# A change to a kernel

A Trainium2 kernel in raw Bass. Each change is traced through the code before it is run; then its result is given, and at the end why.

## The inputs

From the reference program:

~~~python
D_MODEL = 1024
BATCH = 1
SEQ = 512
DEPTH = 2
N_A_LAYERS = DEPTH // 2
N_B_LAYERS = DEPTH - N_A_LAYERS
CHUNK = 128
GMLP_WIDTH = 2 * D_MODEL
GMLP_GROUPS = 16
GMLP_GROUP_DIM = GMLP_WIDTH // GMLP_GROUPS
N_HEADS = 16
HEAD_DIM = D_MODEL // N_HEADS
Q_BLOCK = 128
FFN_HIDDEN = -(-8 * D_MODEL // (3 * 256)) * 256
EPS = 1e-6
DEPTH_2 = 1
D_PLE = 256
M_HEADS = 4
M_QK = 128
M_V = 256
M_WIDTH = M_HEADS * M_V
M_CHUNK = 64
CONV_W = 4
A_HEADS = 8
A_DH = 64
A_WIDTH = A_HEADS * A_DH
IDX_HEADS = 8
IDX_DH = 64
TOPK_MAX = 256
REL_BUCKETS = 32
REL_MAX_DIST = 128
D_MIX = M_WIDTH + A_WIDTH
PROJ_SIZES = [
    M_HEADS * M_QK,
    M_HEADS * M_QK,
    M_WIDTH,
    M_WIDTH,
    M_WIDTH,
    2 * M_HEADS,
    A_WIDTH,
    A_WIDTH,
    A_WIDTH,
    A_WIDTH,
    IDX_HEADS * IDX_DH,
    IDX_DH,
    IDX_HEADS,
]
PROJ_TOTAL = int(sum(PROJ_SIZES))
SPLIT_POINTS = [int(v) for v in np.cumsum(PROJ_SIZES)[:-1]]
_drawn_inputs = setup_inputs
def setup_inputs(seed=0):
    out = dict(first_inputs(seed))
    for name, value in second_inputs(seed + 1).items():
        if name != "x":
            out[name + "_2"] = value
    return out
def setup_inputs(seed=0):
    import zlib
    import numpy as np
    out = dict(_drawn_inputs(seed))
    spreads = {}
    factors = {'pre_mix_g': 2.991,
     'post_ffn_g': 2.735,
     'a_b_in': 8.0,
     'a_ln_g': 8.0,
     'a_ln_b': 48.082,
     'kv_ada_b': 7.92,
     'kv_norm_g': 3.852,
     'k_norm_g': 8.0,
     'b_q_norm_g': 6.575,
     'rel_bias_2': 3.218,
     'm_norm_2': 3.551}
    for name, (base, spread) in spreads.items():
        noise = np.random.default_rng([zlib.crc32(name.encode()), seed]).standard_normal(out[name].shape)
        drawn = base * np.exp(spread * noise) if base else spread * noise
        out[name] = __import__('jax').numpy.asarray(drawn.astype(out[name].dtype))
    for name, factor in factors.items():
        out[name] = (out[name] * factor).astype(out[name].dtype)
    return out
~~~

## The kernel

This version passes the check below. Parts that the changes do not touch are left out, as marked.

~~~python
from contextlib import ExitStack
import numpy as np
import concourse.bass as bass
from concourse import mybir
from concourse.alu_op_type import AluOpType as ALU
F32 = mybir.dt.float32
F32R = mybir.dt.float32r
ACT = mybir.ActivationFunctionType
ds = bass.ds
P = 128
T = 512
NB = T // P
D = 1024
DC = D // P
# ... lines 15 to 19 left out
MH, MQK, MV = 4, 128, 256
# ... lines 21 to 28 left out
KU = 4
RING = 4
REL_BUCKETS, REL_MAX_DIST = 32, 128
ADA_PE = ((0, 0), (0, 1), (1, 0))
ADA_DVE = ((2, 0), (2, 1), (1, 1), (3, 0), (3, 1))
# ... lines 34 to 39 stand in the diff
V_PART = 4
TAIL = 4
UROW = 640
REL_COPIES = 32
# ... lines 44 to 53 left out
class Stage:
    def __init__(self, name, iters, kchunks, reader, token_major=False, second=None, wide=False):
        self.name, self.iters, self.reader, self.token_major, self.wide = name, iters, reader, token_major, wide
        ku = KU // 2 if wide else KU
# ... lines 58 to 63 left out
STAGES = [
    Stage("mlp_v", 4, DC, "dve", True), Stage("mlp_u", 4, DC, "act"), Stage("mlp_out", 1, GC, "dve", True, wide=True),
    Stage("gu0", 11, DC, "dve"), Stage("down0", 1, FC, "dve", True, wide=True),
    Stage("k", 2, DC, "act"), Stage("v", 2, DC, "act", True), Stage("q", 2, DC, "act"),
    Stage("gate", 2, DC, "act"), Stage("fox_out", 1, DC, "dve", True, wide=True),
    Stage("gu1", 11, DC, "dve"), Stage("down1", 1, FC, "dve", True, wide=True),
# ... lines 70 to 84 left out
def build_program(nc, io):
    S = number_stages()
    ctx = ExitStack()
    with ctx:
        def sem(name):
            return ctx.enter_context(nc.semaphore(name))
# ... lines 91 to 98 left out
        K = 1024
# ... lines 100 to 107 left out
        ident = place("ident", [P, P])
        tri = place("tri", [P, P])
        tri_t = place("tri_t", [P, P])
        ones = place("ones", [P, P])
# ... lines 112 to 115 left out
        mod = place("mod", [P, 112])
# ... lines 117 to 119 left out
        scol = place("scol", [P, 8])
        bcol = place("bcol", [P, 8])
        c_act = place("c_act", [P, 8])
# ... lines 123 to 156 left out
        ada_first = place("ada_first", [P, 2, KU, ADA_HALF], at=ph)
        ada_next = place("ada_next", [P, 1 + len(ADA_DVE), KU, ADA_HALF], at=ph + 32 * K)
        ada_setup = place("ada_setup", [P, 3, ADA_HALF], at=ph + 82 * K)
        x_first = place("x_first", [P, DC, T], at=ph + 16 * K)
        ws_raw = place("ws_raw", [P, 16, P], at=ph)
        xs_mlp = place("xs_mlp", [P, NB, D], at=ph)
# ... lines 163 to 221 left out
        ms = ctx.enter_context(nc.psum_tensor("ms", [P, T], F32))
        ada_ps = ctx.enter_context(nc.psum_tensor("ada_ps", [P, T], F32))
        aux = ctx.enter_context(nc.psum_tensor("aux", [P, 2, T], F32))
        landed = [sem(f"w_landed{s}") for s in range(RING)]
        w_split_hi = sem("w_split_hi")
        w_split = sem("w_split")
        w_used = sem("w_used")
        acc_read = {"act": sem("acc_read_act"), "dve": sem("acc_read_dve")}
        ada_first_in = [sem(f"ada_first_in{s}") for s in range(len(ADA_PE))]
# ... lines 231 to 236 stand in the diff
        wf_in, fox_nd_out, xw_in, one_hot_in, rel_u_out, p_landed = (sem(n) for n in (
            "wf_in", "fox_nd_out", "xw_in", "one_hot_in", "rel_u_out", "p_landed"))
        stored, consts, par_t, par_ok, c_ok, xt_ps = (sem(n) for n in (
            "stored", "consts", "par_t", "par_ok", "c_ok", "xt_ps"))
        x_ready, ada_used, ada_ready, ada_sum, ada_col, sq_ready = (sem(n) for n in (
            "x_ready", "ada_used", "ada_ready", "ada_sum", "ada_col", "sq_ready"))
        sum_ready, std_ready, t_ready, h_hi, h_ready = (sem(n) for n in (
            "sum_ready", "std_ready", "t_ready", "h_hi", "h_ready"))
        sg_ready, a_hi, act_ready, ws_masked, wst_ps, wst_ready = (sem(n) for n in (
            "sg_ready", "a_hi", "act_ready", "ws_masked", "wst_ps", "wst_ready"))
        v_added, v_gelu, ln_moments, ln_std, v_norm, r_ps = (sem(n) for n in (
            "v_added", "v_gelu", "ln_moments", "ln_std", "v_norm", "r_ps"))
        r_read, mix_ps, mix_read, hsq_ready, hs_ps, hstd = (sem(n) for n in (
            "r_read", "mix_ps", "mix_read", "hsq_ready", "hs_ps", "hstd"))
        kq_ready, sw_zero, sw_split_hi, sw_split, f_ps, f_read = (sem(n) for n in (
            "kq_ready", "sw_zero", "sw_split_hi", "sw_split", "f_ps", "f_read"))
        ls_abs, ls_log, fox_d_ready, og_ps = (sem(n) for n in (
            "ls_abs", "ls_log", "fox_d_ready", "og_ps"))
        xw_ps, xw_read, iw_ps, ix_ps, ix_relu, ix_added = (sem(n) for n in (
            "xw_ps", "xw_read", "iw_ps", "ix_ps", "ix_relu", "ix_added"))
        xpad_zero, xpad_ready, conv_ready, conv_used, u_ps = (sem(n) for n in (
            "xpad_zero", "xpad_ready", "conv_ready", "conv_used", "u_ps"))
        y_ps = sem("y_ps")
        row_u_ready, dmask_ready, mz_ready, ogate_ready, fg_ready, em_ready = (sem(n) for n in (
            "row_u_ready", "dmask_ready", "mz_ready", "ogate_ready", "fg_ready", "em_ready"))
        mt_ps, mt_ready, mk_scaled, gb_ps, gb_ready, qk_ps = (sem(n) for n in (
            "mt_ps", "mt_ready", "mk_scaled", "gb_ps", "gb_ready", "qk_ps"))
        m_e_ready, m_s_ready, num_ps, r_ready, hm_sq, hm_ready = (sem(n) for n in (
            "m_e_ready", "m_s_ready", "num_ps", "r_ready", "hm_sq", "hm_ready"))
        hm_half = sem("hm_half")
        mix_t, p_t, bdiag_ready, gain_ps, out_ready, hm_std, hm_scaled, diag_ready, ada_first_ps, v_norm_act, ln_ready, gain_ready = (sem(n) for n in (
            "mix_t", "p_t", "bdiag_ready", "gain_ps", "out_ready", "hm_std", "hm_scaled", "diag_ready", "ada_first_ps", "v_norm_act", "ln_ready", "gain_ready"))
        for kind, a in (("fox", fx), ("dsa", dx)):
            a["rb_in"] = [sem(f"{kind}_rb_in{e}") for e in range(2)]
            for n in ("mb_ready", "s_ps", "lg_ready", "e_ready", "t_ps", "pt_act", "pt_dve", "o_ps", "o_read", "sum_read"):
                a[n] = sem(f"{kind}_{n}")
        fx.update(q=q_fox, k=k_fox, v=v_fox, pairs=NH // 2, toeplitz=False, rb_dmas=1, mb_free=None,
                  banks_free=((acc_read["act"], 2 + S["gate"].read0 + S["gate"].groups),))
# ... lines 275 to 295 left out
        def half_columns(w):
            def src(i, j, k0, nk, dst):
                return [(dst, w[k0 * P:(k0 + nk) * P, T * j:T * (j + 1)].rearrange("(k p) n -> p k n", p=P))]
            return src
        def columns(w, c0, step):
            def src(i, j, k0, nk, dst):
# ... lines 302 to 305 left out
        def gu_src(w):
            wv = w.rearrange("(k p) (a f) -> p k a f", p=P, a=2)
            def src(i, j, k0, nk, dst):
# ... lines 309 to 344 left out
        def ada_unit_home(s):
            return ada_first[:, s] if s < 2 else ada_next[:, 0]
        def ada_load(eng, n):
            wide, k = 2 + n // DC, n % DC
# ... lines 349 to 380 left out
        def bank(b):
            return acc[:, b // 2, b % 2, :]
        OUT_BANKS = [[bank(0), bank(1), bank(2), bank(3)], [aux[:, 0, :], aux[:, 1, :], ms[:], ada_ps[:]]]
        GAIN_BANKS = [(aux[:, 0, :], aux[:, 1, :])] * 2 + [(ms[:], ada_ps[:]), (aux[:, 0, :], aux[:, 1, :])]
        XB_BANKS = [(bank(0), aux[:, 0, :]), (bank(1), aux[:, 1, :]), (aux[:, 0, :], aux[:, 1, :]), (ms[:], ada_ps[:])]
        XT_BANKS = [ms[:], aux[:, 0, :], aux[:, 1, :], bank(2), bank(3)]
# ... lines 387 to 420 left out
        def attention_pool(pool, a, part):
            def body(i):
                for e in range(2):
# ... lines 424 to 429 left out
                    for b in range(NB):
                        lo = (NB - 1 - b) * P if a["toeplitz"] else 0
                        last = pool.tensor_tensor(a["mb"][:, e, OFF[b]:OFF[b] + WIDTH[b]], a["rb"][:, e, lo:lo + WIDTH[b]],
                                                  a["mask"][:, OFF[b]:OFF[b] + WIDTH[b]], ALU.add)
# ... lines 434 to 439 left out
        def attention_act(act, a):
# ... lines 441 to 450 left out
            def copy(h):
                act.wait_ge(a["o_ps"], h + 1)
                act.wait_ge(a["t_ps"], 3 * h + 8)
                act.activation(a["pT"][:, T:2 * T], T_BANKS[1][0], ACT.Copy).then_inc(a["pt_act"], 1)
# ... lines 455 to 465 left out
                copy(2 * i)
                exps(i, 3)
                exps(i, 4)
# ... lines 469 to 474 stand in the diff
            def scores(i, part):
                for b, e in S_PARTS[part]:
                    rows = slice(64 * e, 64 * e + 64)
# ... lines 478 to 480 left out
            def transposes(h):
                e = h % 2
                pe.wait_ge(a["e_ready"], 8 * (h // 2) + L_DONE[e])
                for n, (out, blocks) in enumerate(T_BANKS):
                    if n == 1:
                        pe.wait_ge(a["pt_act"], h + 1)
                    else:
                        pe.wait_ge(a["pt_dve"], 2 * h + 1 + n // 2)
# ... lines 489 to 491 left out
                    for s in blocks:
                        for b in range(s, NB):
                            last = pe.transpose(out[:, c:c + P], a["p"][:, e, OFF[b] + s * P:OFF[b] + (s + 1) * P], ident[:])
                            c += P
                    last.then_inc(a["t_ps"], 1)
            def values(h):
                pe.wait_ge(a["pt_act"], h + 2)
                pe.wait_ge(a["pt_dve"], 2 * h + 4)
                pe.wait_ge(a["o_read"], h + 2)
                for b in range(NB):
                    for s in range(b + 1):
                        c = PT_OFF[s] + (b - s) * P
                        last = pe.matmul(ms[:, b * 64:b * 64 + 64], a["pT"][:, c:c + P], a["v"][:, s, h * 64:h * 64 + 64],
                                         start=s == 0, stop=s == b)
                last.then_inc(a["o_ps"], 1)
            for s, value in a["banks_free"]:
# ... lines 508 to 513 stand in the diff
                values(2 * i - 2)
                transposes(2 * i - 1)
                scores(i, 1)
                values(2 * i - 1)
# ... lines 518 to 522 left out
        def attention_dve(dve, a, beside=lambda i: None):
            dve.nop().then_inc(a["lg_ready"], 8)
            dve.nop().then_inc(a["pt_dve"], 2)
            dve.nop().then_inc(a["o_read"], 2)
            dve.nop().then_inc(a["sum_read"], 2)
            def soft(i, part):
                for b, e in L_PARTS[part]:
# ... lines 530 to 535 left out
                    cols = slice(OFF[b], OFF[b] + WIDTH[b])
                    dve.tensor_tensor_reduce(a["p"][:, e, cols], S_BANKS[e][b], a["mb"][:, e, cols], -1.0, 3e38,
                                             ALU.add, ALU.min, negmax[:, e, b:b + 1]).then_inc(a["lg_ready"], 1)
            def copies(h, e):
                dve.wait_ge(a["o_ps"], h + 1)
                for n, s in ((0, 0), (2, 2)):
                    dve.wait_ge(a["t_ps"], 3 * h + 7 + n)
                    dve.tensor_copy(a["pT"][:, PT_OFF[s]:PT_OFF[s] + TW[s]], T_BANKS[n][0][:, 0:TW[s]]).then_inc(a["pt_dve"], 1)
                dve.reciprocal(rowinv[:, e, :], rowsum[:, e, :]).then_inc(a["sum_read"], 1)
                dve.drain()
            def outputs(h, e):
                dve.wait_ge(a["o_ps"], h + 2)
                dve.tensor_tensor(a["o"][:, :, ds(h * 64, 64)], ms[:, 0:NB * 64].rearrange("p (b d) -> p b d", b=NB),
# ... lines 549 to 597 left out
        def split_hi(act, st, i, j, units=slice(None)):
            for x, (_, nk) in list(enumerate(st.units[j]))[units]:
                s = slot_of(st, i, j, x)
                act.wait_ge(landed[s], landed_value(st, i, j, x))
                part = slice(0, KU if st.wide else nk)
                act.activation(w_hi[:, s, part, :], raw[:, s, part, :], ACT.Copy).then_inc(w_split_hi, 1)
        def split_lo(eng, st, i, j, units=slice(None)):
            for x, (_, nk) in list(enumerate(st.units[j]))[units]:
                s = slot_of(st, i, j, x)
                eng.wait_ge(w_split_hi, unit_no(st, i, j, x) + 1)
                part = slice(0, KU if st.wide else nk)
                eng.tensor_tensor(w_lo[:, s, part, :], raw[:, s, part, :], w_hi[:, s, part, :].bitcast(F32),
                                  ALU.subtract).then_inc(w_split, 1)
# ... lines 611 to 623 left out
        def _(sp):
            sp.dma_start(c_row[:], io["c"][0].rearrange("(k p) -> k p", p=P)).then_inc(c_in, 16)
            def ada_unit(dst, unit, landed_sem):
                wide, half = unit
# ... lines 628 to 646 left out
            sp.wait_ge(ada_setup_ready, 3)
# ... lines 648 to 654 left out
            def par(dst, src, s):
                sp.dma_start(dst, src).then_inc(s, 16)
# ... lines 657 to 723 left out
        def _(act):
# ... lines 725 to 727 left out
            def par(dst, src):
                act.dma_start(dst, src).then_inc(par_in, 16)
# ... lines 730 to 732 left out
            act.activation(c_act[:], aux[:, 0, 0:DC], ACT.Silu).then_inc(c_ok, 1)
# ... lines 734 to 769 left out
            def feature_block(name, b, col, shift, keep):
                c = CH[name] + 2 * b + 1
                src = XB_BANKS[b][1]
# ... lines 773 to 787 left out
            def scaled_block(n, b, dst):
                act.wait_ge(xinv_ready, NB // 2 * n + b - 1)
                act.activation(dst[:, b, :], x_tok[:, b, :], ACT.Copy, scale=small[:, 4 + b:5 + b]).then_inc(xn_act, 1)
            def output_stage(n, name, following, normed_name, from_unit, dst, col, shift=None, keep=False):
                st, nx = S[name], S[following]
                split_hi(act, st, 0, 0, slice(from_unit, None))
                split_hi(act, st, 0, 1, slice(0, 2))
                first_squares(n, st)
                split_hi(act, st, 0, 1, slice(2, None))
                act.activation(warm[:], eps[:], ACT.Sqrt)
                output_block(n, st, 0)
                residual_block(n, 0)
                output_block(n, st, 1)
                residual_block(n, 1)
                feature_block(normed_name, 0, col, shift, keep)
                split_hi(act, nx, 0, 0, slice(0, 1))
                feature_block(normed_name, 1, col, shift, keep)
                output_block(n, st, 2)
                split_hi(act, nx, 0, 0, slice(1, 2))
                output_block(n, st, 3)
                residual_block(n, 2)
                split_hi(act, nx, 0, 1, slice(0, 1))
                scaled_block(n, 2, dst)
                residual_block(n, 3)
                split_hi(act, nx, 0, 1, slice(1, 2))
                scaled_block(n, 3, dst)
                feature_block(normed_name, 2, col, shift, keep)
                feature_block(normed_name, 3, col, shift, keep)
            def squares_of_group(src, g):
                for b in range(NB):
                    act.activation(junk[:, b * COLS:(b + 1) * COLS], src[:, b, :], ACT.Square, accum_out=square_sum[:, g, b:b + 1])
# ... lines 819 to 824 left out
            def hi_chunks(name, n, hi, k0=0, free=None):
                for k in range(k0, k0 + n):
# ... lines 827 to 829 left out
                    act.wait_ge(t_ready, c + 1)
                    act.activation(hi[:, k, :], tmp[:, c % 4, :], ACT.Copy).then_inc(h_hi, 1)
            act.activation(warm[:], eps[:], ACT.Sqrt)
            act.wait_ge(x_landed, 16)
# ... lines 834 to 839 stand in the diff
                if k < 2:
                    split_hi(act, S["mlp_v"], 0, 0, slice(k, k + 1))
            hi_chunks("h0", DC, hh)
            def epi_v(st, i, j):
# ... lines 844 to 847 left out
            lead(act, "mlp_v", split_hi, epi_v, "mlp_u", unroll=True)
            split_hi(act, S["mlp_u"], 0, 1)
# ... lines 850 to 856 left out
            def epi_u(st, i, j):
# ... lines 858 to 861 left out
                    ins = act.activation(u[:, col:col + 1, :], sums(j)[:, m:m + 1, :], ACT.Gelu_apprx_tanh, bias=par_b[:, 88 + col:89 + col])
                ins.then_inc(acc_read["act"], 1)
                if g:
                    hi_chunks("y", 2, y_hi, 2 * (g - 1))
# ... lines 866 to 873 stand in the diff
                act.activation(tmp[:, j, :], sums(j)[:, 0, :], ACT.Silu).then_inc(sg_ready, 1)
            lead(act, "gu0", split_hi, gu_epilogue, "down0", started=True)
            output_stage(1, "down0", "k", "hkv", 2, xs_down, scol, mod[:, 48:56], True)
            def head_norm_epilogue(dst, c0):
                def epi(st, i, j):
# ... lines 879 to 885 left out
                    act.activation(dst[:, t:t + 2, :], sums(j), ACT.Copy).then_inc(acc_read["act"], 1)
# ... lines 887 to 889 left out
            def head_deviation(c):
                for m in range(2):
# ... lines 892 to 894 left out
                    act.activation(tmp[:, m, :], aux[:, m, :], ACT.Sqrt, bias=eps[:], scale=1.0 / DH).then_inc(hstd, 1)
            lead(act, "k", split_hi, head_norm_epilogue(k_fox, 0), "v", unroll=True, started=True)
            act.wait_ge(wf_in, 16)
            act.activation(wf_hi[:], wf_raw[:], ACT.Copy).then_inc(sw_split_hi, 1)
            def tokens_epilogue(dst):
                def epi(st, i, j):
                    wait_sums(act, st, i, j)
                    c = COLS * (2 * i + j)
                    act.activation(dst[:, :, c:c + COLS], sums_tok(j), ACT.Copy).then_inc(acc_read["act"], 1)
# ... lines 904 to 915 left out
            lead(act, "v", split_hi, v_epilogue, "q", unroll=True)
# ... lines 917 to 936 left out
            def scaled_epilogue(dst, scale):
                def epi(st, i, j):
                    wait_sums(act, st, i, j)
                    t = 4 * i + 2 * j
                    act.activation(dst[:, t:t + 2, :], sums(j), ACT.Copy, scale=scale).then_inc(acc_read["act"], 1)
                return epi
            def ixq_epilogue(st, i, j):
                scaled_epilogue(ixq, 64.0 ** -0.5)(st, i, j)
                if j == 0:
                    act.wait_ge(xw_in, 16 * 5)
                    act.activation(xw_hi[:], xw_raw[:], ACT.Copy).then_inc(sw_split_hi, 1)
            lead(act, "ixq", split_hi, ixq_epilogue, "mqk", unroll=True, started=True)
            def conv_epilogue(st, i, j):
# ... lines 950 to 961 left out
                act.activation(xpad[:, :, 3:3 + T], sums(j), ACT.Copy).then_inc(acc_read["act"], 1)
# ... lines 963 to 968 left out
            def mv_epilogue(st, i, j):
                wait_sums(act, st, i, j)
                act.activation(mv[:, :, 2 * i + j, 0:MV], sums_tok(j), ACT.Copy).then_inc(acc_read["act"], 1)
            lead(act, "mv", split_hi, mv_epilogue, "aqk", unroll=True)
            act.activation(mk[:], mk[:], ACT.Copy, scale=MQK ** -0.5).then_inc(mk_scaled, 1)
            def aqk_epilogue(st, i, j):
# ... lines 975 to 977 left out
                act.activation(dst, sums(j), ACT.Copy, scale=64.0 ** -0.5 if t < 4 else 1.0).then_inc(acc_read["act"], 1)
# ... lines 979 to 1051 left out
        def _(pool):
# ... lines 1053 to 1084 left out
            def lo_block(name, b):
                for half in range(2):
                    c = CH[name] + 2 * b + half
                    part = slice(4 * half, 4 * half + 4)
                    pool.wait_ge(h_hi, c + 1)
                    pool.tensor_tensor(hl[:, part, tokens_of(b)], block_chunk(c), hh[:, part, tokens_of(b)].bitcast(F32), ALU.subtract).then_inc(h_ready, 1)
            def output_stage(name, following, normed_name, from_unit):
                st, nx = S[name], S[following]
                split_lo(pool, st, 0, 0, slice(from_unit, None))
                split_lo(pool, st, 0, 1)
                lo_block(normed_name, 0)
                split_lo(pool, nx, 0, 0)
                split_lo(pool, nx, 0, 1)
            def nothing(st, i, j):
                pass
            split_lo(pool, S["mlp_v"], 0, 0)
# ... lines 1101 to 1106 left out
            lead(pool, "mlp_v", split_lo, mask_weights, "mlp_u", unroll=True)
            def low_tokens(st, i, j):
                g = 2 * i + j
                if g:
# ... lines 1111 to 1119 stand in the diff
                pool.wait_ge(a_hi, (FC if st.name == "gu1" else 0) + f + 1)
                pool.tensor_tensor(act_lo[:, ds(f, 1), :], tmp[:, 2 + j:3 + j, :], act_hi[:, ds(f, 1), :].bitcast(F32),
                                   ALU.subtract).then_inc(act_ready, 1)
            lead(pool, "gu0", split_lo, gu_epilogue, "down0", started=True)
            output_stage("down0", "k", "hkv", 2)
# ... lines 1125 to 1130 left out
            lead(pool, "k", split_lo, nothing, "v", unroll=True, started=True)
            pool.wait_ge(sw_split_hi, 1)
            pool.tensor_tensor(wf_lo[:], wf_raw[:], wf_hi[:].bitcast(F32), ALU.subtract).then_inc(sw_split, 1)
            lead(pool, "v", split_lo, nothing, "q", unroll=True)
            lo_chunks("h2", DC, hh, hl)
            lead(pool, "q", split_lo, nothing, "gate", unroll=True)
# ... lines 1137 to 1139 left out
            lead(pool, "gate", split_lo, first_masks, "fox_out", unroll=True)
            split_lo(pool, S["fox_out"], 0, 0, slice(2, 4))
            attention_pool(pool, fx, 1)
            lo_chunks("og", DC, og_hi, og_lo)
            output_stage("fox_out", "gu1", "h3", 4)
            lead(pool, "gu1", split_lo, gu_epilogue, "down1", started=True)
            output_stage("down1", "ixq", "h4", 2)
            pool.wait_ge(w_used, S["ixq"].unit0 + RING)
# ... lines 1148 to 1152 left out
            lead(pool, "ixq", split_lo, split_xw, "mqk", unroll=True, started=True)
            for name, following in (("mqk", "mv"), ("mv", "aqk"), ("aqk", "av"), ("av", "mo"), ("mo", "mz")):
                lead(pool, name, split_lo, nothing, following, unroll=True)
# ... lines 1156 to 1160 left out
            lead(pool, "mz", split_lo, mz_epilogue, "az", unroll=True)
            lead(pool, "az", split_lo, nothing, "mix_out", unroll=True)
# ... lines 1163 to 1176 left out
        def _(pe):
# ... lines 1178 to 1255 left out
            def gemm_out(n, name, hi, lo, ready, ready0, before_chunk=None, free=(), apart=False):
# ... lines 1257 to 1303 left out
                def block_unit(b, x):
# ... lines 1305 to 1308 left out
                    entered.add(x)
# ... lines 1310 to 1326 left out
            def wide_columns(q):
# ... lines 1328 to 1330 left out
                for m in range(ADA_WIDE // P):
                    ins = pe.matmul(ada_ps[:, m:m + 1], ada_wide[:, m * P:(m + 1) * P], ones[:, 0:1], start=True, stop=True)
                ins.then_inc(ada_sum, 1)
            def wide_beside(slot0):
                def before_chunk(i, j, k):
                    slot = slot0 + 2 * i + j
# ... lines 1337 to 1342 stand in the diff
                    ins = pe.matmul(bank(0)[:, 4 * wide + m:4 * wide + m + 1], ada_setup[:, wide - 1, m * P:(m + 1) * P], ones[:, 0:1],
                                    start=True, stop=True)
                return ins
            def spread_gain(n):
                pe.wait_ge(bdiag_ready, n + 1)
                for half in range(2):
                    ins = pe.matmul(GAIN_BANKS[n][half], ones[:], gain_row[:, half * T:(half + 1) * T], start=True, stop=True)
                ins.then_inc(gain_ps, 1)
            def first_to_features():
                pe.wait_ge(diag_ready, 1)
# ... lines 1353 to 1359 stand in the diff
                                        start=True, stop=True)
                    ins.then_inc(xt_ps, 1)
            pe.wait_ge(consts, 1)
# ... lines 1363 to 1389 stand in the diff
            def row_sums(q):
                pe.matmul(R_BANKS[q], ones[:], ws_t[:, 4 * q:4 * q + 4, :].rearrange("p g t -> p (g t)"), start=True, stop=True).then_inc(r_ps, 1)
            def token_weights(i, j, k):
                if (i, j, k) == (0, 1, 4):
                    pe.wait_ge(ws_masked, 1)
                    for q in range(4):
                        for n in range(4):
                            ins = pe.transpose(WS_BANKS[q][:, n * P:(n + 1) * P], ws_raw[:, 4 * q + n, :], ident[:])
# ... lines 1398 to 1410 left out
            def mix_tokens(g):
# ... lines 1412 to 1418 left out
                for b in range(NB):
                    ins = pe.matmul(aux[:, g % 2, b * P:(b + 1) * P], v[:, b, g * P:(g + 1) * P], ws_t[:, g, :], start=True, stop=True)
# ... lines 1421 to 1449 left out
            def head_squares(c):
                for t in (c, c + 1):
# ... lines 1452 to 1454 left out
                    pe.matmul(aux[:, t % 2, :], head_ones[:], sq[:, t % 2, :], start=True, stop=True).then_inc(hs_ps, 1)
# ... lines 1456 to 1483 left out
            def to_features(src, k, done_sem, chunk, first):
# ... lines 1485 to 1505 left out
            def indexer_beside(i, j, k):
# ... lines 1507 to 1512 left out
                if (i, j, k) == (0, 0, 3):
                    pe.wait_ge(acc_read["act"], S["mqk"].read0 + 2)
# ... lines 1515 to 1517 left out
                for n in (n0, n0 + 1):
                    b, h = 1 + n // IH, n % IH
                    half = slice(64 * (h % 2), 64 * (h % 2) + 64)
# ... lines 1521 to 1530 left out
            pe.matmul(aux[0:AH, 0, :], rel[:], one_hot[:, 0:T], start=True, stop=True)
            pe.matmul(aux[0:AH, 1, 0:UROW - T], rel[:], one_hot[:, T:UROW], start=True, stop=True).then_inc(u_ps, 1)
# ... lines 1533 to 1541 left out
            for n, src in enumerate((sq[0:MH, 0, :], gate_row[0:MH, :])):
                for b in range(NB):
                    c = (n * NB + b) * MH
                    ins = pe.matmul(ada_ps[:, c:c + MH], src[:, b * P:(b + 1) * P], ident[0:MH, 0:MH], start=True, stop=True)
            ins.then_inc(mt_ps, 1)
            pe.wait_ge(mt_ready, 1)
            def head_gates(h):
                pe.wait_ge(gb_ready, h + 1)
                pe.matmul(ms[:], sel[:, h, :], inv_diag[0:MH].rearrange("p b t -> p (b t)"), start=True, stop=True).then_inc(gb_ps, 1)
            head_gates(0)
            gemm("az", hh, hl, h_ready, CH["h4"], unroll=True)
            pe.wait_ge(acc_read["act"], S["az"].read0 + S["az"].groups + 2)
            def head_products(h):
                pe.wait_ge(m_s_ready, h + 1)
                for s in range(NB):
                    ins = pe.matmul(qk_part(s), mk[:, h, s * P:(s + 1) * P], mq[:, h, s * P:T],
                                    start=True, stop=True)
# ... lines 1559 to 1564 stand in the diff
                    for s in range(b + 1):
                        w = m_s[:, e, TOFF[s] + (b - s) * P:TOFF[s] + (b - s + 1) * P]
                        ins = pe.matmul(M_BANKS[b][:, 0:MV + 1], w, mv[:, s, h, :], start=s == 0, stop=s == b)
                ins.then_inc(num_ps, 1)
            pe.wait_ge(mk_scaled, 1)
            head_products(0)
            head_gates(1)
            for h in range(MH):
                if h + 1 < MH:
                    head_products(h + 1)
# ... lines 1575 to 1580 stand in the diff
            pe.wait_ge(dx["o_read"], AH + 2)
            pe.wait_ge(hm_scaled, NB)
            def mix_chunk(k):
                if k < DC:
# ... lines 1585 to 1589 left out
            def mix_beside(i, j, k):
                if (i, j) == (0, 0) and k + 2 < S["mix_out"].kchunks[0]:
                    mix_chunk(k + 2)
            def x_chunks(i, j):
                g = 2 * i + j
                for k in range(max(2 * g - 2, 0), 2 * g + (2 if g == S["mix_out"].groups - 1 else 0)):
                    pe.wait_ge(acc_read["dve"], S["mix_out"].read0 + k // 2 + 3)
                    if k >= 2:
                        pe.wait_ge(t_ready, CH["xg"] + k - 1)
                    for b in range(NB):
                        ins = pe.transpose(XG_BANKS[k % 2][:, b * P:(b + 1) * P], x_tok[:, b, k * P:(k + 1) * P], ident[:])
# ... lines 1601 to 1604 left out
            for k in range(2):
                for b in range(NB):
                    ins = pe.transpose(aux[:, k, b * P:(b + 1) * P], p_in[:, b, k * P:(k + 1) * P], ident[:])
# ... lines 1608 to 1610 left out
        def _(dve):
            dve.nop().then_inc(acc_read["dve"], 2)
            dve.nop().then_inc(ada_used, 2)
            def ada_chunk(n):
# ... lines 1615 to 1618 left out
                if k == 0:
                    dve.tensor_scalar(ada_wide[:], ada_raw[:, n % 2, :], c_act[:, 0:1], None, ALU.mult).then_inc(ada_used, 1)
                else:
                    dve.drain()
                    dve.scalar_tensor_tensor(ada_wide[:], ada_raw[:, n % 2, :], c_act[:, k:k + 1], ada_wide[:], ALU.mult, ALU.add) \
# ... lines 1624 to 1629 left out
            def wide_finish(q):
                dve.wait_ge(ada_sum, q + 1)
                cols = slice(2 * ADA_SETUP + DC * q, 2 * ADA_SETUP + DC * (q + 1))
                dve.tensor_tensor(mod[:, cols], ada_ps[:, 0:DC], par_a[:, cols], ALU.add).then_inc(ada_col, 1)
            def ada_unit(n):
                wide, half = ADA_DVE[n]
# ... lines 1636 to 1644 left out
                if half:
                    ins.then_inc(ada_setup_ready, 1)
# ... lines 1647 to 1656 left out
            def normed(name, col, shift=None, keep=False, kept=None, kept_sem=None):
                for k in range(DC):
                    c = CH[name] + k
                    free_tmp(c)
                    if kept is not None:
                        src = kept[:, k, :]
                        if kept_sem is not None:
                            dve.wait_ge(kept_sem, k + 1)
                    else:
                        src = XT_BANKS[k % len(XT_BANKS)]
# ... lines 1667 to 1669 left out
                    dve.tensor_scalar(tmp[:, c % 4, :], src, col[:, k:k + 1], shift[:, k:k + 1] if shift is not None else None,
                                      ALU.mult, ALU.add if shift is not None else ALU.bypass).then_inc(t_ready, 1)
# ... lines 1672 to 1689 left out
            def first_products(n):
# ... lines 1691 to 1693 left out
                dve.tensor_scalar(square_sum[:, 2, :], square_sum[:, 0, :], 1.0 / D, EPS, ALU.mult, ALU.add).then_inc(sum_ready, 1)
            def output_tail(n, name, dst, col, shift=None, keep=False):
# ... lines 1696 to 1718 left out
                def features(b):
                    c = CH[name] + 2 * b
                    src = XB_BANKS[b][0]
                    free_tmp(c)
                    dve.wait_ge(xt_ps, XT[name] + 2 * b + 1)
                    if keep:
                        dve.tensor_copy(x_kept[:, 0:4, tokens_of(b)], src.rearrange("p (k n) -> p k n", k=4))
                        dve.drain()
                    for k in range(4):
                        ins = dve.tensor_scalar(feature_home(b, c, 0)[:, k * P:(k + 1) * P], src[:, k * P:(k + 1) * P], col[:, k:k + 1],
                                                shift[:, k:k + 1] if shift is not None else None,
                                                ALU.mult, ALU.add if shift is not None else ALU.bypass)
                    ins.then_inc(t_ready, 1)
                def low_part(b):
                    for half in range(2):
                        c = CH[name] + 2 * b + half
                        part = slice(4 * half, 4 * half + 4)
# ... lines 1736 to 1757 left out
            for n, (dst, r) in enumerate(((par_a, 112), (par_b, 104), (par_c, 74))):
                dve.wait_ge(par_t, n + 1)
                dve.tensor_copy(dst[:, 0:r], bank(1 + n)[:, 0:r]).then_inc(par_ok, 1)
            inverse_deviation(0)
            dve.tensor_tensor(inv_diag[:], ident[:].unsqueeze(1).broadcast_to([P, NB, P]),
                              small[:, 4:8].unsqueeze(2).broadcast_to([P, NB, P]), ALU.mult).then_inc(diag_ready, 1)
            ada_unit(2)
            ada_unit(3)
# ... lines 1766 to 1773 stand in the diff
                st = S[name]
                for g in range(st.groups):
                    epilogue(st, g // 2, g % 2)
            def weights_copies(q):
                dve.wait_ge(wst_ps, q + 1)
                dve.tensor_copy(ws_t[:, 4 * q:4 * q + 4, :].rearrange("p g t -> p (g t)"), (aux[:, 0, :], aux[:, 1, :], ms[:], ada_ps[:])[q]) \
                    .then_inc(wst_ready, 1)
            def token_bias(q):
                dve.wait_ge(r_ps, q + 1)
                src = (aux[:, 0, :], aux[:, 1, :], ms[:], aux[:, 0, :])[q]
                for n in range(4):
                    g = 4 * q + n
                    ins = dve.scalar_tensor_tensor(q_bias[:, g, :], src[:, n * P:(n + 1) * P], par_c[:, 50 + g:51 + g],
                                                   q_bias[:, g, :], ALU.mult, ALU.add)
                ins.then_inc(r_read, 1)
            def v_epilogue(st, i, j):
# ... lines 1790 to 1796 left out
                dve.tensor_tensor(v[:, :, c:c + COLS], sums_tok(j), b_in[:, c:c + COLS].unsqueeze(1).broadcast_to([P, NB, COLS]),
                                  ALU.add).then_inc(acc_read["dve"], 1)
# ... lines 1799 to 1809 left out
                if (i, j) == (2, 1):
                    token_bias(3)
                    gain_diagonal(par_b[:, 16:24], mod[:, 16:24])
# ... lines 1813 to 1826 left out
            def mixed_pair(p):
                for g in (2 * p, 2 * p + 1):
# ... lines 1829 to 1831 left out
                    dve.scalar_tensor_tensor(tmp[:, c % 4, :].rearrange("p (b t) -> p b t", b=NB), aux[:, g % 2, :].rearrange("p (b t) -> p b t", b=NB),
                                             par_c[:, 34 + g:35 + g], q_bias[:, g:g + 1, :].broadcast_to([P, NB, P]),
                                             ALU.mult, ALU.add).then_inc(mix_read, 1)
                dve.wait_ge(acc_read["act"], S["mlp_u"].read0 + p + 3)
# ... lines 1836 to 1894 left out
            dve.tensor_scalar(gl_f[:, 0, :], aux[0:NH, 0, :], kvbf[:], None, ALU.add).then_inc(f_read, 1)
# ... lines 1896 to 1902 left out
            for k in range(DC):
# ... lines 1904 to 1906 left out
                dve.tensor_tensor(tmp[:, c % 4, :], aux[:, k % 2, :], gate[:, k, :], ALU.mult).then_inc(t_ready, 1)
# ... lines 1908 to 1930 left out
            def add_head(n):
# ... lines 1932 to 1936 left out
                else:
                    dve.drain()
                    dve.scalar_tensor_tensor(part, IX_HOMES[n % 4][:, 0:WIDTH[b]], iw[:, b, h:h + 1], part, ALU.mult, ALU.add).then_inc(ix_added, 1)
# ... lines 1940 to 1991 left out
            dve.tensor_tensor(gate_row[0:MH, :], run_max, sq[0:MH, 1, :], ALU.add).then_inc(fg_ready, 1)
            dve.nop().then_inc(gb_ready, 1)
            dve.wait_ge(mt_ps, 1)
            dve.tensor_copy(mt[:].rearrange("p n b h -> p (n b h)"), ada_ps[:, 0:2 * NB * MH]).then_inc(mt_ready, 1)
            dve.drain()
            def head_decays(h):
# ... lines 1998 to 2001 left out
                dve.tensor_tensor(tmp[:, 1, :].rearrange("p (b t) -> p b t", b=NB), tmp[:, 0, :].rearrange("p (b t) -> p b t", b=NB),
                                  tri_t[:].unsqueeze(1).broadcast_to([P, NB, P]), ALU.add).then_inc(gb_ready, 1)
# ... lines 2004 to 2047 left out
            for k in range(12):
# ... lines 2049 to 2054 left out
                else:
                    dve.tensor_tensor(tmp[:, c % 4, :], aux[:, k % 2, :], az[:, k - 8, :], ALU.mult).then_inc(t_ready, 1)
# ... lines 2057 to 2062 left out
            for g in range(st.groups):
                wait_sums(dve, st, g // 2, g % 2)
                part = x_tok[:, :, g * COLS:(g + 1) * COLS]
                dve.tensor_tensor(part, part, sums_tok(g % 2), ALU.add).then_inc(acc_read["dve"], 1)
# ... lines 2067 to 2070 left out
            for k in range(2):
# ... lines 2072 to 2074 left out
                dve.tensor_copy(tmp[:, c % 4, :], aux[:, k, :]).then_inc(t_ready, 1)
            st = S["ple"]
            for i in range(st.iters):
# ... lines 2078 to 2084 left out
                dve.tensor_tensor(part, part, tmp[:, 2:4, :].rearrange("p a (b n) -> p (a b) n", b=2), ALU.add).then_inc(x_ready, 1)
# ... lines 2086 to 2110 left out
~~~

## The check

Each version is built for the chip and then run in the instruction-level simulator with its race detector on. The run must end, and the outputs must be finite and agree with the reference within bounds. A version can fail by a data race, a semaphore race, a deadlock, NaN or inf, wrong values, a read of memory that it has not written, or a refusal by the build. The simulator fills memory that was never written with NaN and refuses most reads of bytes that still belong to an earlier tile.

## Change 1, to the kernel above

~~~diff
--- before.py
+++ after.py
@@ -34,6 +34,7 @@
 ADA_HALF = 512
 ADA_SETUP = 8
 ADA_WIDE = 1024
+WARM = 10
 ADA_WIDES = 12
 ADA_SLOTS = 48
 IX_STEP = 6
@@ -231,6 +232,7 @@
         ada_next_in = [sem(f"ada_next_in{s}") for s in range(len(ADA_DVE))]
         ada_landed = [sem("ada_landed0"), sem("ada_landed1")]
         c_in, c_ps, ada_setup_ready, kept_ready = sem("c_in"), sem("c_ps"), sem("ada_setup_ready"), sem("kept_ready")
+        row_ps, row_sb = sem("row_ps"), sem("row_sb")
         xstd_ready, xinv_ready, xn_dve, xn_act = (sem(n) for n in ("xstd_ready", "xinv_ready", "xn_dve", "xn_act"))
         par_in, x_landed, ws_in, b_in_in, q_bias_in, gates_in = (sem(n) for n in (
             "par_in", "x_landed", "ws_in", "b_in_in", "q_bias_in", "gates_in"))
@@ -469,6 +471,9 @@
             def last(n):
                 copy(n - 1)
             attention_loop(act, a, first, step, last)
+        def warm_products(pe, dst):
+            for _ in range(WARM):
+                pe.matmul(dst, ident[:], ident[:], start=True, stop=True)
         def attention_pe(pe, a):
             pe.nop().then_inc(a["t_ps"], 6)
             pe.nop().then_inc(a["o_ps"], 1)
@@ -508,6 +513,8 @@
                 pe.wait_ge(s, value)
             scores(0, 0)
             scores(0, 1)
+            pe.wait_ge(a["pt_dve"], 1)
+            warm_products(pe, aux[:, 0, 0:P])
             transposes(0)
             for i in range(1, a["pairs"]):
                 scores(i, 0)
@@ -834,6 +841,9 @@
             for b in range(NB):
                 block_squares(b)
             act.activation(small[:, 0:NB], square_sum[:, 4, :], ACT.Sqrt, bias=eps[:], scale=1.0 / D).then_inc(std_ready, 1)
+            for wide, src in enumerate((ada_ps, bank(1))):
+                act.wait_ge(row_ps, wide + 1)
+                act.activation(ada_first[0:1, wide, 0, :], src[0:1, :], ACT.Copy).then_inc(row_sb, 1)
             for k in range(DC):
                 act.wait_ge(xt_ps, k + 1)
                 act.activation(x_first[:, k, :], XT_BANKS[k % len(XT_BANKS)], ACT.Copy).then_inc(kept_ready, 1)
@@ -866,8 +876,9 @@
                 if g < S["mlp_u"].groups - 1:
                     ada_slot_load(act, 9 + g)
             lead(act, "mlp_u", split_hi, epi_u, "mlp_out", unroll=True, started=True)
+            split_hi(act, S["mlp_out"], 0, 0, slice(2, 4))
             hi_chunks("y", 2, y_hi, GC - 2)
-            output_stage(0, "mlp_out", "gu0", "h1", 2, xs_mlp, scol, mod[:, 24:32])
+            output_stage(0, "mlp_out", "gu0", "h1", 4, xs_mlp, scol, mod[:, 24:32])
             def gu_epilogue(st, i, j):
                 wait_sums(act, st, i, j)
                 act.wait_ge(acc_read["dve"], st.read0 + 2 * i + j + 1)
@@ -1111,9 +1122,10 @@
                     lo_tokens(2 * g - 2)
                     lo_tokens(2 * g - 1)
             lead(pool, "mlp_u", split_lo, low_tokens, "mlp_out", unroll=True)
+            split_lo(pool, S["mlp_out"], 0, 0, slice(2, 4))
             lo_tokens(GC - 2)
             lo_tokens(GC - 1)
-            output_stage("mlp_out", "gu0", "h1", 2)
+            output_stage("mlp_out", "gu0", "h1", 4)
             pool.nop().then_inc(act_ready, 2)
             def gu_epilogue(st, i, j):
                 f = 2 * i + j
@@ -1337,6 +1349,11 @@
                     if k == 2 and slot % 4 == 0 and slot:
                         wide_columns(slot // 4 - 1)
                 return before_chunk
+            def row_columns(wide):
+                pe.wait_ge(row_sb, wide + 1)
+                for m in range(4):
+                    pe.matmul(bank(0)[:, 4 * wide + m:4 * wide + m + 1], ada_first[0:1, wide, 0, m * P:(m + 1) * P], ones[0:1, 0:1],
+                              start=True, stop=True)
             def setup_sums(wide, at):
                 pe.wait_ge(ada_setup_ready, at)
                 for m in range(4):
@@ -1353,7 +1370,9 @@
                 for k in range(DC):
                     if k >= len(XT_BANKS):
                         pe.wait_ge(kept_ready, k - len(XT_BANKS) + 1)
-                    if k == 3:
+                    if k == 2:
+                        row_columns(1)
+                    if k == 5:
                         setup_sums(3, 3).then_inc(ada_first_ps, 1)
                     for b in range(NB):
                         ins = pe.matmul(XT_BANKS[k % len(XT_BANKS)][:, b * P:(b + 1) * P], x_tok[:, b, k * P:(k + 1) * P], inv_diag[:, b, :],
@@ -1363,27 +1382,24 @@
             pe.wait_ge(c_in, 16)
             pe.transpose(aux[:, 0, 0:DC], c_row[:], ident[0:DC, 0:DC]).then_inc(c_ps, 1)
             pe.wait_ge(c_ok, 1)
-            def column_unit(s):
+            def row_unit(s, dst):
                 wide, half = ADA_PE[s]
                 pe.wait_ge(ada_first_in[s], 16)
-                for m in range(4):
-                    at = m + (4 * wide if half == 0 else 2 * ADA_SETUP)
-                    dst = bank(0)[:, at:at + 1]
-                    for k in range(KU):
-                        pe.matmul(dst, ada_unit_home(s)[:, k, m * P:(m + 1) * P], c_act[:, KU * half + k:KU * half + k + 1],
-                                  start=k == 0, stop=wide == 0 and k == KU - 1)
-                    if wide == 1:
-                        if m == 0:
-                            pe.wait_ge(ada_setup_ready, 2)
-                        pe.matmul(dst, ada_setup[:, 0, m * P:(m + 1) * P], ones[:, 0:1], start=False, stop=True)
-            column_unit(0)
+                for k in range(KU):
+                    ins = pe.matmul(dst, c_act[:, KU * half + k:KU * half + k + 1], ada_unit_home(s)[:, k, :],
+                                    start=half == 0 and k == 0, stop=half == 1 and k == KU - 1)
+                return ins
+            row_unit(0, ada_ps[0:1, :])
             pe.wait_ge(par_in, 16 * 19)
             for n, r in enumerate((112, 104, 74)):
                 pe.transpose(bank(1 + n)[:, 0:r], rows[0:r, n, :], ident[0:r, 0:r]).then_inc(par_t, 1)
-            column_unit(1)
             setup_sums(2, 1)
-            column_unit(2)
+            row_unit(1, ada_ps[0:1, :]).then_inc(row_ps, 1)
             pe.wait_ge(par_ok, 3)
+            row_unit(2, bank(1)[0:1, :])
+            pe.wait_ge(ada_setup_ready, 2)
+            pe.matmul(bank(1)[0:1, :], ones[:, 0:1], ada_setup[:, 0, :], start=False, stop=True).then_inc(row_ps, 1)
+            row_columns(0)
             first_to_features()
             WS_BANKS = [aux[:, 0, :], aux[:, 1, :], ms[:], ada_ps[:]]
             R_BANKS = [aux[:, 0, :], aux[:, 1, :], ms[:], aux[:, 0, :]]
@@ -1559,6 +1575,8 @@
                 ins.then_inc(qk_ps, 1)
             def head_values(h, e):
                 pe.wait_ge(m_s_ready, h + 2)
+                if h == MH - 1:
+                    warm_products(pe, ms[:, 0:P])
                 pe.wait_ge(hm_ready, h + 1)
                 pe.wait_ge(hm_sq, 2 * h + 1)
                 for b in range(NB):
@@ -1575,6 +1593,7 @@
                 if h + 2 < MH:
                     head_gates(h + 2)
                 head_values(h, h % 2)
+            warm_products(pe, ms[:, 0:P])
             pe.wait_ge(hm_ready, MH + 1)
             pe.wait_ge(hm_sq, 2 * MH + 1)
             attention_pe(pe, dx)
@@ -1766,8 +1785,6 @@
             ada_unit(4)
             dve.wait_ge(ada_first_ps, 1)
             dve.tensor_tensor(mod[:, 0:2 * ADA_SETUP], bank(0)[:, 0:2 * ADA_SETUP], par_a[:, 0:2 * ADA_SETUP], ALU.add)
-            dve.drain()
-            dve.tensor_tensor(mod[:, 0:4], bank(0)[:, 2 * ADA_SETUP:2 * ADA_SETUP + 4], mod[:, 0:4], ALU.add)
             modulation(par_b[:, 0:8], mod[:, 8:16])
             normed("h0", scol[:], mod[:, 0:8], kept=x_first, kept_sem=kept_ready)
             def each_group(name, epilogue):
~~~

### Trace

1. The diff, hunk by hunk.
 - `WARM = 10`; semaphores `row_ps` and `row_sb`.
 - `warm_products`: ten `ident` x `ident` products into a given PSUM slice.
 - `attention_pe`: wait `pt_dve >= 1`, then warm products into `aux[:, 0, 0:P]`.
 - ACT: copies row 0 of `ada_ps` and `bank(1)` into `ada_first[0:1, wide, 0, :]`, with `row_ps` and `row_sb`.
 - ACT and Pool: units 2 and 3 of `mlp_out` are split before the last y chunks; `from_unit` goes from 2 to 4.
 - PE: `column_unit` becomes `row_unit` plus `row_columns`; `setup_sums(3, 3)` moves from k = 3 to k = 5.
 - `head_values` and the end of the head loop: warm products into `ms[:, 0:P]`.
 - DVE: a drain and the add of columns 16 to 19 go.

2. Row arithmetic. `row_unit` has lhsT `c_act[:, k:k+1]` of [128, 1] and rhs [128, 512]; the output is [1, 512], one full bank. This is a legal F32 product. ADA_PE is (0,0), (0,1), (1,0). Unit 0 starts at k = 0 and leaves the group open. Unit 1 has half 1, start False, and stops at k = 3. Unit 2 starts in `bank(1)`, and the `ones[:, 0:1]` by `ada_setup[:, 0, :]` product closes it with wide 1's second half summed over the partitions. All eight k terms of both wides are present, matching the old columns 0 to 3 plus 16 to 19, and 4 to 7.

3. Does a second `start=True` clear the open group in `ada_ps`? Between units 0 and 1 PE issues the three parameter transposes into banks 1, 2, 3 and `setup_sums(2, 1)` into `bank(0)`. The Trainium skill's PSUM page limits the clearing to the bank containing the output, so `ada_ps` keeps its bits. In `bank(1)` nothing stands between unit 2 and its closing product. That suspicion closes.

4. `bank(1)` earlier holds a transpose that DVE reads under `par_ok`. `pe.wait_ge(par_ok, 3)` stands before `row_unit(2, ...)`, so the read has finished. ACT's read of `bank(1)` follows `row_ps` 2, and PE does not write that bank again in the transposition: XT_BANKS are ms, aux 0, aux 1, bank 2 and bank 3. ACT's read of `ada_ps` follows `row_ps` 1, and PE meets `row_sb` 1 in `row_columns(0)` before any later use of `ada_ps`.

5. `row_columns`: lhsT [1, 128], rhs `ones[0:1, 0:1]`, output a [128, 1] column. Wide 0 fills columns 0 to 3 and wide 1 fills 4 to 7; `setup_sums` fills 8 to 11 and 12 to 15. DVE reads 0:16 after `ada_first_ps`, whose increment sits on the k = 5 product. `row_columns(1)` is at k = 2, earlier on the same queue, and the Trainium skill's TensorE page has matmuls finishing in program order. Column 16 has no reader left.

6. Who owns `ada_first[0:1, wide, 0, :]`? Slot 0 was read by unit 0 and slot 1 by unit 1; ACT writes after `row_ps` 1, on unit 1's last product, so both reads are done. `x_first` starts at ph + 16K, and `ada_first` takes 2 * 4 * 512 * 4 = 16 KiB, so they touch without overlap. `ws_raw` is placed at ph and takes 8 KiB, which is slot 0, including the new wide 0 row. Can its load come before `row_columns(0)`? The load and its wait are in left-out lines; only `sp.wait_ge(ada_setup_ready, 3)` is printed nearby. Wait count 3 comes from DVE after `ada_unit(4)`, while `row_columns(0)` needs only count 2. A load gated by that count alone would not be ordered with the row; one gated by `ada_first_ps` or `xt_ps` would be. The printed lines do not decide it.

7. Deadlock at start. ACT: squares, `std_ready`, wait `row_ps` 1, wait `row_ps` 2, then the kept copies. PE: unit 0, transposes, `setup_sums(2, 1)`, unit 1, `par_ok`, unit 2, `ada_setup_ready` 2, then `row_sb`. DVE produces count 2 in `ada_unit(2)`, since ADA_DVE[2] is (1, 1), after `inverse_deviation(0)`, which rests on `std_ready`; ACT raises that before its new waits. PE then issues k = 0 and 1, waits `row_sb` 2, which ACT raises straight after `row_ps` 2, and ACT proceeds to `xt_ps` 1. At k = 5 PE waits `kept_ready` 1 and `ada_setup_ready` 3, neither depending on `ada_first_ps`. No cycle.

8. Removed block on DVE. Before: add into `mod[:, 0:16]`, drain, add into 0:4, `modulation(par_b[:, 0:8], mod[:, 8:16])`. After: the first add is directly before `modulation`, which reads 8:16. Does anything drain between them? The body of `modulation` is left out. In the old text the second add's result in `mod[:, 0:4]` is a shift operand of `normed`, so a drain exists in `modulation` or at the head of `normed`; which end it stands at is not printed. The Trainium skill says that a same-engine read-after-write on VectorE is not safe without an intervening wait or op, so a body without a leading drain would race. The point stays open.

9. `mlp_out` units. Wide stages have two chunks per unit, so 16 chunks give 8 units over RING 4. Units 0 and 1 are split ahead as before; 2 and 3 now come after the `mlp_u` lead, and `output_stage` takes 4 to 7. Slots for 2 and 3 are freed by the last `mlp_u` units, whose sums ACT has already waited for. ACT's split waits only for `landed`; Pool's waits for `w_split_hi`, which ACT raises before `hi_chunks`. Each unit is still split once, in ascending order. Unit 4 needs slot 0 used by PE, and comes after the y chunks on both engines, so no cycle. `fox_out` uses the same 2:4 then 4 order in printed Pool lines.

10. Warm products in attention. `pt_dve` starts with a nop of 2, and `transposes(0)` waits for `2 * 0 + 1 = 1` for its first bank. The new wait equals that. T_BANKS is not printed; with `ms` used for outputs and `pt_dve` guarding DVE banks, `aux[:, 0, :]` as the first of them fits. The later transposes overwrite on the same in-order queue.

11. Warm products in `ms`. `head_values(3)` waits `m_s_ready` 5 before them. `ms` holds head 3's gates, the last `head_gates`, issued at h = 1. m_s for head 3 is made from the decays that DVE reads from `ms`, so the reader is finished. The products after the loop write `ms` again with no new gate tile between, and attention outputs come later on PE. The operands `ident` are constants under `consts`.

12. Forecast. No printed line produces a wrong value, a cycle or a bank conflict. The riskiest new access is the wide 0 row in `ada_first[0:1, 0, 0, :]`, which shares bytes with `ws_raw`: `pe.wait_ge(row_sb, wide + 1)` orders its write before its read, and the ordering with the `ws_raw` load rests on a left-out wait. The lost drain before `modulation` is the second doubt. Either would show first as a data race. The balance favours a pass.

Verdict before the run: it passes the check (chance of passing: 64 in 100).

### Result

The version failed with a data race.

~~~text
RaceCondition: Single-core race (core 0)
READ(mod_63) without proper synchronization with prior op WRITE(mod_63) which is DVE instruction #26, but this READ is only synchronized with DVE instructions through #25.
Prior Instruction I-15018 : DVE TensorTensor wait:S[ada_first_ps]>=1 out=[dt.float32@mod_63_set:[[112, 128], [1, 16]]] in=[dt.float32@acc_set:[[2048, 128], [1, 16]], dt.float32@par_a_60_set:[[112, 128], [1, 16]]] op=AluOpType.add 
Current Instruction I-15019 : DVE TensorScalarPtr out=[dt.float32@scol_66_set:[[8, 128], [1, 8]]] in=[dt.float32@mod_63_set+8:[[112, 128], [1, 8]], 1, dt.float32@par_b_61_set:[[112, 128], [1, 8]]] op0=AluOpType.add reverse0=False op1=AluOpType.mult reverse1=False apply_transpose=False is_tensor_scalar_addr=False is_scalar_tensor_tensor=True is_tensor_tensor_scan=False negate_second_output=False 
~~~

## Trying a fix

Step 8 found this: instruction #26, I-15018, is the add into `mod[:, 0:16]`; I-15019 reads `mod` from +8 to make `scol`, ordered only through #25. The deleted `dve.drain()` must return between the add and `modulation`; the deleted second add need not.

~~~diff
--- before.py
+++ after.py
@@ -1786,4 +1786,5 @@
             dve.wait_ge(ada_first_ps, 1)
             dve.tensor_tensor(mod[:, 0:2 * ADA_SETUP], bank(0)[:, 0:2 * ADA_SETUP], par_a[:, 0:2 * ADA_SETUP], ALU.add)
+            dve.drain()
             modulation(par_b[:, 0:8], mod[:, 8:16])
             normed("h0", scol[:], mod[:, 0:8], kept=x_first, kept_sem=kept_ready)
~~~

The drain finishes the add before `modulation` reads columns 8 to 15, and also before `normed` takes columns 0 to 7 as its shift. It adds no semaphore count and no wait on another engine, so no cycle can arise. What remains is a fault that this early race hid: the wide 0 row shares bytes with `ws_raw`, whose load is left out, and the warm products rest on unprinted bank lists. A pass is the likelier outcome. Chance of passing: 80 in 100.

The patched version passed the check.

The run confirms that the missing order before `modulation` was the fault, and reports no other in the simulator; the patched version was not run on a chip. The patch cures it: one `dve.drain()` returns, and the second add stays deleted. It gives up only the removal of that drain. The drain was not the only remedy: a wait on a semaphore raised by the add would order the read as well. The warm products and the `ws_raw` overlap passed along with the rest, with no run testing them alone.

## Why change 1 failed

The rule behind the message is on the Trainium skill's VectorE page: the automatic pipeline flush between two DVE ops does not make a same-engine read-after-write safe. Before the change, the explicit drain protected this read. A chip is likely exposed, since this is an immediate dependent read; this 8-column case was not run on one.

The trace in hindsight. Step 8 reached the place and asked the right question, then left it open, and the forecast weighed it as the second doubt. Step 8 inferred that, because `mod[:, 0:4]` feeds `normed`, "a drain exists in `modulation` or at the head of `normed`". That inference concerns columns 0 to 3 as a shift; it gives no protection to columns 8 to 15, which `modulation` reads first.

The printed diff was stronger evidence: the drain and the second add stood before the call taking `mod[:, 8:16]`, and both went with nothing put in their place. The VectorE page names a semaphore or an intervening op among what removes the stale read; that the explicit drain also satisfies the check is shown by the patched version's pass.

Step 12 wrongly forecast a pass and ranked the `ws_raw` overlap above this place; the message does not name that pair. The patched version passes with `row_columns` and `ws_raw` unchanged, so the simulator found no fault there; the wait that step 6 looked for remains unprinted.

To carry over. When a change deletes a `dve.drain()` or a wait, alone or together with the instruction it served, check every column that earlier DVE instructions wrote, not only those the deleted instruction touched, against the DVE reads that follow: adjacency on VectorE does not order a read after a write.
